# A change to a kernel

A Trainium2 kernel in raw Bass. Each change is traced through the code before it is run; then its result is given, and at the end why.

## The inputs

From the reference program:

~~~python
D_MODEL = 1024
BATCH = 1
SEQ = 256
DEPTH = 2
DEC_BATCH = 8
DEC_SEQ = 8
PAST_LEN = 1024
PAGE_SIZE = 128
HEAD_DIM = 64
N_MIX_HEADS = D_MODEL // HEAD_DIM
A_HEADS = 6
B_HEADS = 5
C_HEADS = N_MIX_HEADS - A_HEADS - B_HEADS
C_DK = 64
C_DV = HEAD_DIM
D_MIX = (A_HEADS + B_HEADS) * HEAD_DIM + C_HEADS * C_DV
D_FF = 2816
MOBA_BLOCK = 256
MOBA_TOPK = 3
MOBA_Q_BLOCK = 16
FOX_Q_BLOCK = 128
HGRN_CHUNK = 64
ROPE_THETA = 10000.0
FOX_BIAS_INIT = 2.0
EPS = 1e-6
NEG_BIG = -1e30
IN_SPLIT_SIZES = (A_HEADS * HEAD_DIM,) * 3 + (B_HEADS * HEAD_DIM,) * 3 + (B_HEADS,) + (C_HEADS * C_DK, C_HEADS * C_DK, C_HEADS * C_DV, C_HEADS * C_DV)
D_IN = sum(IN_SPLIT_SIZES)
kernel_name = 'hymba_moba_fox_hgrn2_macaron_step'
~~~

The reference program's inputs, by name, type and shape:

~~~text
x_prompt: float32 [1, 256, 1024]
x_sample: float32 [8, 8, 1024]
cache_moba_k: float32 [2, 80, 128, 6, 64]
cache_moba_v: float32 [2, 80, 128, 6, 64]
cache_fox_k: float32 [2, 80, 128, 5, 64]
cache_fox_v: float32 [2, 80, 128, 5, 64]
cache_fox_logf: float32 [2, 80, 128, 5]
state_hgrn: float32 [2, 8, 5, 64, 64]
page_table: int32 [8, 8]
norm_ffn1_g: float32 [2, 1024]
ffn1_w_gate: float32 [2, 1024, 2816]
ffn1_w_up: float32 [2, 1024, 2816]
ffn1_w_down: float32 [2, 2816, 1024]
norm_mix_g: float32 [2, 1024]
w_in: float32 [2, 1024, 3397]
fox_f_bias: float32 [2, 5]
hgrn_lb_logits: float32 [2, 320]
hgrn_norm_g: float32 [2, 64]
w_out: float32 [2, 1024, 1024]
norm_ffn2_g: float32 [2, 1024]
ffn2_w_gate: float32 [2, 1024, 2816]
ffn2_w_up: float32 [2, 1024, 2816]
ffn2_w_down: float32 [2, 2816, 1024]
norm_final_g: float32 [1024]
~~~

## The kernel

This version passes the check below. Parts that the changes do not touch are left out, as marked.

~~~python
import itertools
from contextlib import ExitStack
import numpy as np
import concourse.bass as bass
from concourse import mybir
F32 = mybir.dt.float32
F32R = mybir.dt.float32r
I32 = mybir.dt.int32
U32 = mybir.dt.uint32
ALU = mybir.AluOpType
ACT = mybir.ActivationFunctionType
AX = mybir.AxisListType
ds = bass.ds
D, SEQ, DEPTH, DB, DS = 1024, 256, 2, 8, 8
PAST, PAGE = 1024, 128
HD, AH, BH, CH = 64, 6, 5, 5
FF = 2816
NS = DB * DS
NT = SEQ + NS
KT_D = D // 128
FT = FF // 128
NPG = PAST // PAGE
NPOOL = DB * NPG * 5 // 4
# ... lines 24 to 27 left out
AW, BW = AH * HD, BH * HD
NH = AH + BH
# ... lines 30 to 34 left out
for _n, _w in (("qa", AW), ("ka", AW), ("va", AW), ("qf", BW), ("kf", BW), ("vf", BW), ("ff", BH),
               ("qc", BW), ("fc", BW), ("ic", BW), ("gc", BW)):
# ... lines 37 to 39 left out
TILES, T = [], {}
for _n in ("qa", "qf", "ka", "kf", "ff", "qc", "fc", "gc", "va", "vf", "ic"):
    T[_n] = len(TILES)
    if _n == "ff":
        TILES += [_col[_n]]
    elif _n in ("qa", "ka", "va", "qf", "kf", "vf"):
        TILES += [_col[_n] + 128 * j for j in range(3)]
    else:
# ... lines 48 to 53 stand in the diff
HEADS5 = [(0, 0), (0, 1), (1, 0), (1, 1), (2, 1)]
ORD = [0, 2, 1, 3, 4]
HCOL = [0, 64, 128, 192, 320]
GU, DOWN, WIN, WOUT = FT // 2, 6, WIN_CHUNKS // 2, 4
OFF = {"ffn1": 0, "down1": GU, "win": GU + DOWN, "wout": GU + DOWN + WIN,
       "ffn2": GU + DOWN + WIN + WOUT, "down2": 2 * GU + DOWN + WIN + WOUT}
USES = 2 * GU + 2 * DOWN + WIN + WOUT
# ... lines 61 to 68 left out
def constants():
# ... lines 70 to 112 left out
    for e, (g, at) in enumerate(((0, 0), (0, 8), (1, 0), (1, 8), (0, 16))):
# ... lines 114 to 119 left out
GROUP_ROWS = (32, 32, 32, 16)
# ... lines 121 to 123 left out
def ring_units():
    order = []
    for L in range(DEPTH):
        order += [(L, "keys", 0, u) for u in range(3)]
        for i in range(BLOCKS):
# ... lines 129 to 139 left out
            if i == END0 + 3:
                order += [(L, "states", j) for j in range(3)]
# ... lines 142 to 149 left out
UNIT = {name: n for n, name in enumerate(ring_units())}
# ... lines 151 to 180 left out
def trunk(nc, a, outs):
    ctx = ExitStack()
    with ctx:
# ... lines 184 to 194 left out
        fb = sb("fb", [BH, DEPTH])
        pages = sb("pages", [1, DB * NPG], I32)
        past = sb("past", [128, DEPTH * BH * DB * NPG])
        qz = sb("qz", [128, DB, 8, 32])
        ncn = sb("ncn", [BH, NT + 64])
        tokn = sb("tokn", [NS, BH])
# ... lines 201 to 203 left out
        tmp = [sb(f"tmp{j}", [128, NT]) for j in range(4)]
# ... lines 205 to 224 left out
        P = sb("P", [128, 32 * NT + 64])
        pt = lambda n: P[:, n * NT:(n + 1) * NT]
        ROW_AT = [384 * n for n in (0, 2, 1, 3, 4)]
        p3 = lambda n: P[:, n * NT:(n + 3) * NT].rearrange("p (j t) -> p j t", j=3)
        tokp = sb("tokp", [128, 2, 5 * 384])
        toks = sb("toks", [128, 5 * 384])
# ... lines 231 to 237 left out
        states = sb("states", [128, 3, DB, 64])
# ... lines 239 to 247 left out
        page_column = b[0][0:DB * NPG, 0:1 + DEPTH].bitcast(I32)
        past_logf = [b[1 + l][0:DB * NPG, 0:PAGE * BH] for l in range(DEPTH)]
        x_rows = [P[:, n * D:(n + 1) * D] for n in range(3)]
        q_decayed = tmp[0][:, 0:192].rearrange("p (j t) -> p j t", j=3)
        state_decay = tmp[0][:, 192:216].rearrange("p (j t) -> p j t", j=3)
        a_samples = tmp[1][0:NS, :].rearrange("p (h t) -> p h t", h=CH)
        prompt_state = tmp[3][:, 0:192].rearrange("p (j t) -> p j t", j=3)
        mixed = P[:, T["va"] * NT:(T["va"] + 8) * NT].rearrange("p (j t) -> p j t", j=8)
# ... lines 256 to 261 left out
        scaled = [tokp[0:ROWS, n // 2, 768 * (n % 2):768 * (n % 2) + 256] for n in range(NBLK)]
        new_scaled = toks[0:ROWS, 0:NS]
        past_of = past[:, :].rearrange("p (l h b g) -> p l b g h", l=DEPTH, h=BH, b=DB)
        newb = b[4][0:NS, 0:DB * ROWS].rearrange("p (b c) -> p b c", b=DB)
        spread_values = [x[0:NS, 0:512] for x in (b[0], P[:, T["qc"] * NT:], P[:, T["fc"] * NT:], b[3], b[2])]
# ... lines 267 to 290 left out
        win_ready, win_used = sem("win_ready"), sem("win_used")
        rot_ready, roped = sem("rot_ready"), sem("roped")
        qf_scaled = sem("qf_scaled")
        z_ready, z_exp, lf_ready = sem("z_ready"), sem("z_ln"), sem("lf_ready")
        rows_turned, rows_copied_dve, rows_copied_act = sem("rows_turned"), sem("rows_copied_dve"), sem("rows_copied_act")
# ... lines 296 to 299 left out
        rec_sigmoids_ready, rec_qk_ready, rec_logf_ready = (sem(n) for n in ("rec_sigmoids_ready", "rec_qk_ready", "rec_logf_ready"))
# ... lines 301 to 303 left out
        spread_values_ready, sample_states_done, states_in = (sem(n) for n in ("spread_values_ready", "sample_states_done", "states_in"))
        prompt_state_ready, prompt_state_copied, state_products_ready = (sem(n) for n in ("prompt_state_ready", "prompt_state_copied", "state_products_ready"))
        k_in = [sem(f"k_in{j}") for j in range(4)]
        v_in = [sem(f"v_in{j}") for j in range(NPG)]
# ... lines 308 to 325 left out
        out_tok, out_st = sem("out_tok"), sem("out_state")
# ... lines 327 to 340 left out
        def _(sp):
            def fill(s, use, parts):
                sp.wait_ge(split_done[s], use + 1)
                for n, (dst, src) in enumerate(parts):
                    ins = sp.dma_start(dst, src)
                    ins.then_inc(raw_in[s], 16 if len(parts) == 2 else 32)
            def gu_chunk(f, L, i):
                u = L * USES + OFF[f"ffn{f + 1}"] + i
                for s, w in ((0, wg[f]), (1, wu[f])):
                    fill(s, u, [(raw[s][:, :, :], gu_v(w)[:, ds(L * 8, 8), ds(i * 256, 256)])])
            def down_chunks(f, L):
                wdv = wd[f].rearrange("l (k p) n -> p (l k) n", p=128)
                with sp.Fori(0, 2) as m:
                    for n in range(6):
                        dp, kk = divmod(n, 3)
                        nk = 8 if kk < 2 else FT - 16
                        fill(n % 2, L * USES + OFF[f"down{f + 1}"] + m * 3 + n // 2,
                             [(raw[n % 2][:, 0:nk, :], wdv[:, ds(L * FT + kk * 8, nk), ds(m * 512 + dp * 256, 256)])])
            def wout_chunks(L, m):
                u = L * USES + OFF["wout"] + m
                rows = lambda r0, n: a["w_out"][ds(L, 1), r0:r0 + n, ds(m * 256, 256)]
                fill(0, u, [(raw[0][:, 0:5, :], rows(0, 640).rearrange("l (k p) n -> p (l k) n", p=128))])
                sp.wait_ge(split_done[1], u + 1)
                sp.dma_start(raw[1][0:64, 0, :], rows(640, 64).rearrange("l p n -> (l p) n")).then_inc(wout_in, 16)
                fill(1, u, [(raw[1][64:128, 0, :], rows(960, 64).rearrange("l p n -> (l p) n")),
                            (raw[1][:, 1:3, :], rows(704, 256).rearrange("l (k p) n -> p (l k) n", p=128))])
            sp.dma_start(K[:, 0:128], a["consts"][:, 0:128]).then_inc(ident_in, 16)
            xp = a["x_prompt"].rearrange("b (n p) d -> (b n) p d", p=128)
            for n in range(2):
                sp.dma_start(x_rows[n], xp[n]).then_inc(x_in[n], 16)
            sp.dma_start(x_rows[2][0:NS, :], a["x_sample"].rearrange("b t d -> (b t) d")).then_inc(x_in[2], 16)
            gu_chunk(0, 0, 0)
            sp.dma_start(pages[:, :], a["page_table"].rearrange("(o b) n -> o (b n)", o=1)).then_inc(page_table_in, 16)
            sp.dma_start(K[:, 128:], a["consts"][:, 128:]).then_inc(tables_in, 16)
            sp.wait_ge(page_table_in, 16)
            for L in range(DEPTH):
                with sp.Fori(1, GU) as i:
# ... lines 378 to 380 left out
                for c in range(WIN_CHUNKS):
                    s = c % 2
                    fill(s, L * USES + OFF["win"] + c // 2,
                         [(raw[s][:, :, 128 * j:128 * j + 128],
                           winv[:, ds(L * 8, 8), TILES[2 * c + j]:TILES[2 * c + j] + 128]) for j in range(min(2, WIN_TILES - 2 * c))])
                kmv = a["cache_moba_k"].rearrange("l n p h d -> p (l n) (h d)")
                kfv = a["cache_fox_k"].rearrange("l n p h d -> p (l n) (h d)")
                def key_page(q, pg):
                    Q, s = L * DB + q, pg % 4
                    if q == 0 and pg < 4:
                        for w in range(2):
                            sp.wait_ge(split_done[w], L * USES + OFF["wout"] + 1)
                    else:
                        block, a_ = divmod(Q * NPG + pg - 4, 2)
                        sp.wait_ge(keys_turned, 3 * block + 2 + a_)
# ... lines 396 to 425 stand in the diff
                for j, (hs, p0) in enumerate(((0, 0), (2, 0), (4, 64))):
                    nh = 2 - p0 // 64
                    sp.dma_start(outs["hgrn_state_prompt"][ds(L, 1), 0, hs:hs + nh, :, :].rearrange("l h d e -> (l h d) e"),
                                 prompt_state[p0:128, j, :]).then_inc(out_st, 16)
                    sp.dma_start(outs["hgrn_state_sample"][ds(L, 1), :, hs:hs + nh, :, :].rearrange("l b h d e -> (l h d) b e"),
                                 states[p0:128, j, :, :]).then_inc(out_st, 16)
                sp.wait_ge(keys_turned, (L + 1) * BLOCKS * 3)
                for m in range(4):
                    wout_chunks(L, m)
                with sp.Fori(0, GU) as i:
# ... lines 436 to 438 left out
                for s, w in ((0, wg[0]), (1, wu[0])):
                    fill(s, L * USES + USES, [(raw[s][:, :, :], gu_v(w)[:, ds(nl * 8, 8), 0:256])])
            for n in range(3):
                sp.wait_ge(y_copied, 2 * (n + 1))
                rows = 128 if n < 2 else NS
                dst = outs["y_prompt"].rearrange("b (n p) d -> (b n) p d", p=128)[n] if n < 2 else \
                    outs["y_sample"].rearrange("b t d -> (b t) d")
                sp.dma_start(dst, P[0:rows, n * 1024:(n + 1) * 1024]).then_inc(f_out, 16)
            sp.wait_ge(f_out, 48)
            sp.wait_ge(out_tok, 10 * 16 * DEPTH)
            sp.wait_ge(out_st, 6 * 16 * DEPTH)
            for s in range(2):
                sp.wait_ge(raw_in[s], 32 * (DEPTH * USES + 1))
        @block.gpsimd
        def _(pool):
# ... lines 454 to 464 left out
            for L in range(DEPTH):
                def add_past(i):
                    q, n = divmod(i, NBLK)
                    if i < 2:
                        pool.wait_ge(pads_cleared, L + 1)
                    else:
                        pool.wait_ge(keys_turned, 3 * (L * BLOCKS + i - 1))
                    pg = 2 * (n % 2)
                    pool.tensor_copy(key_pages[:, pg:pg + 2, AW + BW:AW + BW + BH], past_of[:, L, q, 2 * n:2 * n + 2, :]).then_inc(past_in, 1)
                def load_values(q, half):
                    for pg in range(4 * half, 4 * half + 4):
                        pool.wait_ge(values_used, (L * DB + q) * NPG + pg + 1)
# ... lines 477 to 486 stand in the diff
                add_past(2)
                for i in range(BLOCKS):
                    q, n = divmod(i, NBLK)
                    if i + 3 < BLOCKS:
                        add_past(i + 3)
# ... lines 492 to 494 left out
        def _(act):
# ... lines 496 to 510 left out
            def silu(n, j):
                act.wait_ge(gate_scaled, n + 3)
                act.activation(tmp[j][:, :], tmp[j][:, :], ACT.Silu).then_inc(silu_done, 1)
            def gate_up(f, L, i):
                u = L * USES + OFF[f"ffn{f + 1}"] + i
# ... lines 516 to 519 left out
            def ffn(f, L, after):
                w0 = L * 3 + 2 * f
                u0 = L * USES + OFF[f"ffn{f + 1}"]
# ... lines 523 to 530 left out
                u0 = L * USES + OFF[f"down{f + 1}"]
# ... lines 532 to 537 left out
            with nc.allow_non_contiguous_dma(reason="small parameters"):
                for l in range(DEPTH):
                    for w, name in enumerate(("norm_ffn1_g", "norm_mix_g", "norm_ffn2_g")):
# ... lines 541 to 558 left out
            for L in range(DEPTH):
                ffn(0, L, xh)
                hi(1, L * USES + OFF["win"])
                norm(L * 3 + 1)
                def copy_rows(m):
                    g, tt = divmod(m, 3)
                    r = 128 if tt < 2 else NS
                    act.wait_ge(rows_turned, L * 15 + m + 1)
                    act.activation(tok(tt)[0:r, ROW_AT[g]:ROW_AT[g] + 384], PS[0:r, 7, 0:384], ACT.Copy).then_inc(rows_copied_act, 1)
                of = lambda n: b[n][:, :].rearrange("p (j t) -> p j t", j=3)
                for c in range(2, WIN_CHUNKS):
                    hi(c % 2, L * USES + OFF["win"] + c // 2, 8, 256 if c < WIN_CHUNKS - 1 else 128)
# ... lines 571 to 601 stand in the diff
                    bank = ring_bank(L, "keys", i, u)
                    act.wait_ge(keys_turned, (L * BLOCKS + i) * 3 + u + 1)
                    if L * BLOCKS + i >= 2:
                        act.wait_ge(block_scores_done, L * BLOCKS + i - 1)
                    act.activation(keys_t[i % 2][:, 4 * u:4 * u + 4, :], PS[:, bank, :].rearrange("p (j c) -> p j c", j=4), ACT.Copy).then_inc(read_act[bank], 1)
                def block_exp(i):
                    q, n = divmod(i, NBLK)
                    Q = L * DB + q
# ... lines 610 to 620 left out
                def block_factors(q):
# ... lines 622 to 626 left out
                    if q == 0:
                        act.wait_ge(out_tok, (L + 1) * 160)
# ... lines 629 to 675 left out
                def rec_rstd():
                    for j in range(3):
                        bank = ring_bank(L, "squares", j)
                        act.wait_ge(rec_mean_squares_ready, L * 3 + j + 1)
                        act.activation(b[3][:, j * NT:(j + 1) * NT], PS[:, bank, 0:NT], ACT.Ln, bias=cst("eps"), scale=1.0 / HD).then_inc(read_act[bank], 1)
# ... lines 681 to 722 left out
                hi(0, L * USES + OFF["wout"], 5)
                act.wait_ge(outputs_copied, (L + 1) * DB)
                act.activation(oh[:, :, SEQ:NT], mixed[:, :, SEQ:NT], ACT.Copy).then_inc(out_hi_ready, 1)
                for p in range(4):
                    u = L * USES + OFF["wout"] + p
# ... lines 728 to 735 left out
        def _(dve):
# ... lines 737 to 739 left out
            def give(s, n=1):
                dve.sem_inc(s, n)
            def lo(s, use, nk=8, w=256):
                dve.wait_ge(hi_done[s], use + 1)
                dve.tensor_tensor(wlo[s][:, 0:nk, 0:w], raw[s][:, 0:nk, 0:w], whi[s][:, 0:nk, 0:w].bitcast(F32), ALU.subtract).then_inc(split_done[s], 1)
# ... lines 745 to 747 left out
            def low(w, k, hs, ls):
                dve.wait_ge(xh_ready, w * KT_D + k + 1)
                dve.scalar_tensor_tensor(ls[:, k, :], xt(k), gains[:, w * 8 + k:w * 8 + k + 1], hs[:, k, :].bitcast(F32),
                                         ALU.mult, ALU.subtract).then_inc(xl_ready, 1)
            def square(k):
                link(dve.tensor_tensor(tmp[2][:, :], xt(k), xt(k), ALU.mult))
                link(dve.tensor_tensor(sqsum[:, :], sqsum[:, :], tmp[2][:, :], ALU.add))
# ... lines 755 to 766 left out
            def ffn(f, L, after):
                w0 = L * 3 + 2 * f
                u0 = L * USES + OFF[f"ffn{f + 1}"]
                def gate(i, j):
                    tile_done(dve, j, gate_ready, L * 2 * GU + f * GU + i, 0, u0 + i)
                    dve.tensor_tensor(tmp[j][:, :], PS[:, j, 0:NT], rstd[:, :], ALU.mult).then_inc(gate_scaled, 1)
                def up(i, j):
# ... lines 774 to 776 left out
                    dve.tensor_tensor(tmp[2 + j][:, :], tmp[j][:, :], PS[:, 2 + j, 0:NT], ALU.mult).then_inc(up_used, 1)
                    dve.wait_ge(up_used, n + 3)
                    hs, ls = hh[:, ds(i * 2 + j, 1), :], hl[:, ds(i * 2 + j, 1), :]
# ... lines 780 to 782 left out
                    dve.tensor_tensor(ls, t, hs.bitcast(F32), ALU.subtract).then_inc(h_done, 1)
                def gate_up(i):
                    gate(i, 0)
                    gate(i, 1)
                    lo(0, u0 + i + 1)
                    up(i, 0)
                    up(i, 1)
                if f == 1:
                    dve.wait_ge(out_tok, L * 10 * 16 + 10 * 16)
                    dve.wait_ge(out_st, L * 96 + 96)
                lo(1, u0)
# ... lines 794 to 797 left out
                with dve.Fori(1, GU) as i:
                    ch.enter(i - 1, 4)
                    lo(1, u0 + i)
# ... lines 801 to 804 left out
                u0 = L * USES + OFF[f"down{f + 1}"]
                for n in range(12):
                    lo((n + 1) % 2, u0 + (n + 1) // 2)
                    if n % 3 == 2:
                        accumulate(w0 + 1, n // 3, 0.5, n % 2, u0 + n // 2, after)
                give(sqsum_ready)
            for s, n in ((split_done[0], 1), (split_done[1], 1), (w_free[0], 1), (w_free[1], 1), (gate_scaled, 2), (up_used, 2), (acc_used, 4),
                         (win_used, 4), (values_used, NPG)):
                give(s, n)
# ... lines 814 to 827 left out
            give(x_ready, KT_D)
            dve.wait_ge(gains_turned, 1)
            link(dve.tensor_copy(gains[:, :], PS[:, 6, 0:DEPTH * 24 + 8]))
            give(gains_ready)
            lo(0, 0)
# ... lines 833 to 837 left out
            give(sqsum_ready)
            G = DB * NPG
            lft, later = tok(0)[:, 0:640], tok(1)[:, 0:640]
            l4 = lambda x: x.rearrange("p (l h b g) -> p (l h b) g", l=DEPTH, h=BH, b=DB)
            def later_pages():
# ... lines 843 to 846 left out
                for pg in range(NPG - 2, -1, -1):
                    link(dve.tensor_tensor(l4(later)[:, :, pg:pg + 1], l4(later)[:, :, pg + 1:pg + 2], l4(lft)[:, :, pg + 1:pg + 2], ALU.add))
                give(later_pages_ready)
            def past_sums():
# ... lines 851 to 853 left out
                give(past_sums_copied)
# ... lines 855 to 863 left out
            for L in range(DEPTH):
                ffn(0, L, (xh, xl))
                lo(1, L * USES + OFF["win"])
# ... lines 867 to 869 left out
                def rope(n):
                    sc = SCALE if n < 3 else 1.0
                    dve.wait_ge(rot_ready, L * 6 + n + 1)
                    t1, t2 = tmp[2 * (n % 2)], tmp[2 * (n % 2) + 1]
                    link(dve.scalar_tensor_tensor(t1[:, :], pt(ROPED[n]), sc, cst("cos"), ALU.mult, ALU.mult))
                    link(dve.scalar_tensor_tensor(t2[:, :], PS[:, 4 + n % 2, 0:NT], sc, cst("sin"), ALU.mult, ALU.mult))
                    dve.tensor_tensor(pt(ROPED[n]), t1[:, :], t2[:, :], ALU.add).then_inc(roped, 1)
                z, e1, e2 = (tmp[j][0:BH, :] for j in range(3))
                def forget_logits():
                    dve.wait_ge(roped, L * 6 + 6)
                    link(dve.tensor_scalar(z, pt(T["ff"])[0:BH, :], fb[:, L:L + 1], None, ALU.add))
                    dve.scalar_tensor_tensor(e1, z, -1.0, z, ALU.mult, ALU.max).then_inc(z_ready, 1)
                def forget_exps():
                    dve.wait_ge(z_exp, L * 2 + 1)
                    dve.tensor_scalar(e2, e2, 1.0, None, ALU.add).then_inc(z_ready, 1)
                def forget_logs():
                    dve.wait_ge(z_exp, L * 2 + 2)
                    link(dve.scalar_tensor_tensor(pt(T["ff"])[0:BH, :], z, 0.0, e1, ALU.min, ALU.subtract))
                    dve.tensor_tensor_scan(ncn[:, 0:NT], cst("reset")[0:BH, :], pt(T["ff"])[0:BH, :], 0.0, ALU.mult, ALU.subtract).then_inc(lf_ready, 1)
                def copy_rows(m):
                    g, tt = divmod(m, 3)
                    r = 128 if tt < 2 else NS
                    dve.wait_ge(rows_turned, L * 15 + m + 1)
                    dve.tensor_copy(tok(tt)[0:r, ROW_AT[g]:ROW_AT[g] + 384], PS[0:r, 6, 0:384]).then_inc(rows_copied_dve, 1)
                def copy_forget():
                    dve.wait_ge(forget_turned, L + 1)
                    ch.mark(dve.tensor_copy(tokf[:, 0:2, :], PS[:, 5, 0:16].rearrange("p (t c) -> p t c", t=2)[:, :, 0:BH]))
                    ch.mark(dve.tensor_copy(tokf[0:NS, 2, :], PS[0:NS, 5, 16:16 + BH]))
                    ch.mark(dve.tensor_copy(tokn[:, :], PS[0:NS, 5, 24:24 + BH]))
                    ch.catch_up()
                    give(forget_copied)
                def new_mask():
                    nm = cst("newmask")[0:NS, :].rearrange("p (b o t) -> p b o t", b=DB, o=1)
                    ch.mark(dve.tensor_copy(newb[:, :, :].rearrange("p b (h t) -> p b h t", t=DS), nm.to_broadcast([NS, DB, ROWS // DS, DS])))
                def new_forget():
                    ch.catch_up()
                    for h, n, row in ((0, 2, 64), (4, 1, 80), (2, 2, 96)):
                        v = newb[:, :, row:row + 8 * n].rearrange("p b (h t) -> p b h t", t=DS)
                        ch.mark(dve.tensor_tensor(v, v, tokn[:, h:h + n].rearrange("p (a h o) -> p a h o", a=1, o=1).to_broadcast([NS, DB, n, DS]), ALU.add))
                def decode_queries():
                    dve.wait_ge(qf_scaled, L + 1)
                    dve.wait_ge(roped, L * 6 + 6)
                    queries = P[:, 0:6 * NT].rearrange("p (j t) -> p j t", j=6)[:, :, SEQ:NT].rearrange("p j (b t) -> p j b t", t=DS)
                    half = slice(0, 64), slice(64, 128)
                    turned = lambda r, j0, at: qz[r, :, j0, at:at + DS].rearrange("p b j t -> p j b t")
                    ch.mark(dve.tensor_copy(turned(half[0], slice(0, 8, 2), 0), queries[half[0], 1:5]))
                    ch.mark(dve.tensor_copy(turned(half[1], slice(0, 8, 2), 8), queries[half[1], 1:5]))
                    ch.mark(dve.tensor_copy(turned(half[0], slice(1, 6, 4), 16), queries[half[0], 0:6:5]))
                    ch.mark(dve.tensor_copy(turned(half[1], slice(3, 4), 16), queries[half[1], 0:1]))
                    ch.catch_up()
                    give(decode_queries_ready)
                def mask_new_scores():
                    dve.wait_ge(new_scores_ready, L * 2 + 2)
                    ch.catch_up()
                    nbv = newb[:, :, :].rearrange("p b (j c) -> p b j c", c=16)[:, :, 0:7:2, :].rearrange("p b j c -> p j b c")
                    ch.mark(dve.tensor_tensor(nbv, nbv, PS[0:NS, 4, :].rearrange("p (j b c) -> p j b c", j=4, b=DB), ALU.add))
                    nbv = newb[:, :, 16:80].rearrange("p b (j c) -> p b j c", j=2)[:, :, :, 0:8]
                    ch.mark(dve.tensor_tensor(nbv, nbv, PS[0:NS, 5, 0:128].rearrange("p (b j c) -> p b j c", b=DB, j=2), ALU.add))
                    nbv = newb[:, :, 80:88]
                    ch.mark(dve.tensor_tensor(nbv, nbv, PS[0:NS, 5, 128:192].rearrange("p (b c) -> p b c", b=DB), ALU.add))
                    ch.catch_up()
                    give(new_scores_masked)
                def copy_new_scores():
                    dve.wait_ge(new_scores_turned, L + 1)
                    link(dve.tensor_copy(new_row_all[:, :, :], PS[0:ROWS, 4, :].rearrange("p (b c) -> p b c", b=DB)))
                    link(dve.tensor_reduce(minus_max[:, :, NBLK], new_row_all[:, :, :], AX.X, ALU.max, negate=True))
# ... lines 936 to 942 stand in the diff
                    link(dve.tensor_tensor(g3, g3, V(2), ALU.mult))
                def rec_keys(j):
                    dve.wait_ge(rec_logf_ready, L * 3 + 3)
                    t = pt(T["fc"] + j)
                    ch.mark(dve.tensor_scalar(t, t, lbt[:, L, 3 + j:4 + j], None, ALU.mult))
                    ch.mark(dve.tensor_tensor_scan(V(2)[:, j, :], cst("reset"), V(0)[:, j, :], 0.0, ALU.mult, ALU.add))
                def projected(t):
                    c, j = divmod(t, 2)
                    u = L * USES + OFF["win"] + c // 2
                    if t == WIN_TILES - 1:
                        dve.wait_ge(w_free[c % 2], u + 2)
                    else:
                        tile_done(dve, j, win_ready, L * (WIN_CHUNKS - 1) + c, c % 2, u)
# ... lines 956 to 1013 stand in the diff
                    bank = ring_bank(L, "keys", i, u)
                    dve.wait_ge(keys_turned, (L * BLOCKS + i) * 3 + u + 1)
                    if L * BLOCKS + i >= 2:
                        dve.wait_ge(block_scores_done, L * BLOCKS + i - 1)
                    dve.tensor_copy(keys_t[i % 2][:, 4 * u:4 * u + 4, :], PS[:, bank, :].rearrange("p (j c) -> p j c", j=4)).then_inc(read_dve[bank], 1)
                copy_rows(12)
                copy_keys(0, 1)
                copy_rows(14)
                rec_keys(2)
                ch.mark(dve.memset(a_samples[:, :, :], 0.0))
                ch.catch_up()
                give(rec_qk_ready)
# ... lines 1026 to 1064 left out
                def copy_outputs(q):
# ... lines 1066 to 1076 left out
                    give(outputs_copied)
# ... lines 1078 to 1108 left out
                def take_diagonal():
# ... lines 1110 to 1122 left out
                    give(level_products_taken)
                def take(n):
# ... lines 1125 to 1129 left out
                    for hf, (a0, a1) in enumerate(((0, 2), (2, 5))):
# ... lines 1131 to 1141 left out
                    give(level_products_taken)
# ... lines 1143 to 1152 left out
                def level_factors(l):
# ... lines 1154 to 1158 left out
                    give(level_factors_ready)
                def end_logs():
# ... lines 1161 to 1164 left out
                    give(decay_logs_ready)
# ... lines 1166 to 1198 left out
                def sample_states():
                    for j in range(3):
# ... lines 1201 to 1203 left out
                        dve.tensor_tensor(states[r, j, :, :], states[r, j, :, :], PS[r, bank, :].rearrange("p (b e) -> p b e", b=DB), ALU.add).then_inc(read_dve[bank], 1)
                    for j in range(3):
                        dve.wait_ge(*was_read(L, "states", j))
# ... lines 1207 to 1281 left out
                for p in range(4):
                    u = L * USES + OFF["wout"] + p
                    lo(1, u, 3)
                    lo(0, u + 1, 5 if p < 3 else 8)
                    accumulate(L * 3 + 2, p, 1.0, 1, u, (xh, xl))
                give(sqsum_ready)
# ... lines 1288 to 1299 left out
        def _(te):
            ident = cst("ident")
            def dense(out, wslot, cols, rhs, ktiles, start, stop, x_ready=None):
                hs, ls = rhs
                last = None
                for n, (kt, at, r) in enumerate(ktiles):
                    if x_ready is not None:
                        te.wait_ge(x_ready[0], x_ready[1] + n + 1)
                    for m, (w, x) in enumerate(((whi, hs), (wlo, hs), (whi, ls))):
# ... lines 1309 to 1317 left out
            def ffn(f, L):
# ... lines 1319 to 1321 left out
                u0 = L * USES + OFF[f"ffn{f + 1}"]
# ... lines 1323 to 1338 left out
                u0 = L * USES + OFF[f"down{f + 1}"]
# ... lines 1340 to 1366 left out
            G = DB * NPG
            def turn_past():
                te.wait_ge(past_logf_in, 32)
                for l in range(DEPTH):
                    for h in range(BH):
                        last = te.transpose(PS[:, 4 + l, h * G:(h + 1) * G], past_logf[l].rearrange("p (k h) -> p h k", h=BH)[:, h, :], ident[0:G, 0:G])
# ... lines 1373 to 1379 left out
            for L in range(DEPTH):
                ffn(0, L)
                def rotate(n):
                    te.wait_ge(win_used, L * 32 + 4 + ROPED[n] + 1)
                    if n >= 2:
                        te.wait_ge(roped, L * 6 + n - 1)
                    te.matmul(PS[:, 4 + n % 2, 0:NT], cst("perm"), pt(ROPED[n]), start=True, stop=True).then_inc(rot_ready, 1)
                def turn_rows(m):
                    g, tt = divmod(m, 3)
                    t0 = T[ROW_GROUPS[g]]
                    if g == 0:
                        te.wait_ge(roped, L * 6 + 6)
                    else:
                        te.wait_ge(win_used, L * 32 + 4 + t0 + 3)
                    if m >= 2:
                        te.wait_ge(rows_copied_act if m % 2 else rows_copied_dve, L * (7 if m % 2 else 8) + m // 2)
                    settle(te)
                    r = 128 if tt < 2 else NS
                    for j in range(3):
                        at = (t0 + j) * NT + tt * 128
                        last = te.transpose(PS[0:r, 6 + m % 2, 128 * j:128 * j + 128], P[:, at:at + r], ident)
                    last.then_inc(rows_turned, 1)
                def turn_forget():
# ... lines 1403 to 1405 left out
                    for tt in range(3):
                        at, r = T["ff"] * NT + tt * 128, 128 if tt < 2 else NS
                        te.transpose(PS[0:r, 5, 8 * tt:8 * tt + BH], P[0:BH, at:at + r], ident[0:BH, 0:BH])
                    te.transpose(PS[0:NS, 5, 24:24 + BH], ncn[:, SEQ:NT], ident[0:BH, 0:BH]).then_inc(forget_turned, 1)
                def new_scores():
# ... lines 1411 to 1413 left out
                    new_keys = lambda pr: pt(T["ka"] + pr)[:, SEQ:NT]
# ... lines 1415 to 1419 left out
                def turn_new_scores():
                    te.wait_ge(new_scores_masked, L + 1)
                    for b_ in range(DB):
                        last = te.transpose(PS[0:ROWS, 4, 64 * b_:64 * b_ + 64], newb[:, b_, :], ident[0:NS, 0:NS])
                    last.then_inc(new_scores_turned, 1)
                for t in range(WIN_TILES):
                    c, j = divmod(t, 2)
                    if j == 0:
                        chunk(c % 2, L * USES + OFF["win"] + c // 2)
                    te.wait_ge(win_used, L * 32 + t + 1)
                    dense(PS[:, t % 4, 0:NT], c % 2, slice(128 * j, 128 * j + 128), (xh, xl),
                          [(k, k, ALLR) for k in range(KT_D)], True, True,
                          (xl_ready, (L * 3 + 1) * KT_D) if t == 0 else None).then_inc(w_free[c % 2] if j or t == WIN_TILES - 1 else win_ready, 1)
                    if t == 0:
                        norm(L * 3 + 1)
                    if t == 3 and L == 0:
# ... lines 1436 to 1453 stand in the diff
                        turn_rows(8)
# ... lines 1455 to 1461 stand in the diff
                        te.wait_ge(*was_read(*PREVIOUS[name]))
                    settle(te)
                    return ring_bank(*name)
                def turn_keys(i, u):
                    q, n = divmod(i, NBLK)
                    bank = ring(L, "keys", i, u)
                    for j in range(4):
                        a_, pr = divmod(4 * u + j, 6)
                        pg = 2 * n + a_
                        if j == 0 or pr == 0:
                            te.wait_ge(k_in[pg % 4], ((L * DB + q) * 2 + pg // 4) * 32 + 32)
                        if u == 0 and j == 0:
                            te.wait_ge(past_in, L * BLOCKS + i + 1)
                        last = te.transpose(PS[:, bank, 128 * j:128 * j + 128], key_pages[:, pg % 4, 128 * pr:128 * pr + 128], ident)
                    last.then_inc(keys_turned, 1)
                turn_rows(12)
                turn_rows(13)
                for u in range(3):
                    turn_keys(0, u)
                turn_rows(14)
                def block_scores(i):
# ... lines 1483 to 1489 left out
                    o = [PS[32 * g:32 * g + w, 3 + n % 2, 256 * (n // 2):256 * (n // 2) + 256] for g, w in enumerate(GROUP_ROWS)]
                    k = keys_t[i % 2][:, :, :].rearrange("p (a j) c -> p j a c", a=2)
                    for m in range(2):
                        for g, w in enumerate(GROUP_ROWS):
# ... lines 1494 to 1507 left out
                def values(q):
# ... lines 1509 to 1512 left out
                    groups = [slice(32 * g, 32 * g + w) for g, w in enumerate(GROUP_ROWS)]
                    for pg in range(NPG):
                        te.wait_ge(v_in[pg], Q * 32 + 32)
                        for g, c in enumerate(GROUP_PAIR):
                            te.matmul(PS[groups[g], bank, 0:128], weight_cols[:, pg, groups[g]], value_pages[:, pg, c:c + 128], start=pg == 0, stop=False, skip_group_check=True)
                        for g, (c, to) in enumerate(GROUP_REST):
                            last = te.matmul(PS[groups[g], bank, to:to + 64], weight_cols[:, pg, groups[g]], value_pages[:, pg, c:c + 64], start=False, stop=False, skip_group_check=True)
                        last.then_inc(values_used, 1)
                    new_value = lambda c: toks[0:NS, c + (384 if c < AW else 3 * 384 - AW):]
                    for g, c in enumerate(GROUP_PAIR):
                        te.matmul(PS[groups[g], bank, 0:128], weight_cols[0:NS, NPG, groups[g]], new_value(c)[:, 0:128], start=False, stop=True, skip_group_check=True)
                    for g, (c, to) in enumerate(GROUP_REST):
                        last = te.matmul(PS[groups[g], bank, to:to + 64], weight_cols[0:NS, NPG, groups[g]], new_value(c)[:, 0:64], start=False, stop=True, skip_group_check=True)
# ... lines 1526 to 1532 left out
                def prompt_scores(h):
                    hf = h % 2
                    r = slice(64 * hf, 64 * hf + 64)
                    qt, kt = pt(T["qa"] + h // 2), pt(T["ka"] + h // 2)
                    if h:
                        te.wait_ge(prompt_scores_read, L * NH + h)
                    for t in range(2):
                        out = PS[:, 5, 128 * t:128 * t + 128 * (t + 1)]
                        last = te.matmul(out, qt[r, 128 * t:128 * t + 128], kt[r, 0:128 * (t + 1)], start=True, stop=h < AH)
                        if h >= AH:
                            e = h - AH
                            last = te.matmul(out, ident[0:BH, e:e + 1].to_broadcast([BH, 128]), ncn[:, 0:128 * (t + 1)], start=False, stop=True)
                    last.then_inc(prompt_scores_ready, 1)
                def turn_probs(n):
                    te.wait_ge(prompt_probs_ready, L * 2 * NH + 2 * n + 2)
                    if n == 0:
                        te.wait_ge(rows_copied_dve, L * 8 + 8)
                        te.wait_ge(rows_copied_act, L * 7 + 7)
# ... lines 1551 to 1568 left out
                def products(n):
# ... lines 1570 to 1579 left out
                    for at, h in enumerate(ORD):
# ... lines 1581 to 1583 left out
                        if n == 0:
                            kk, qq = pt(T["fc"] + j)[r, :], pt(T["qc"] + j)[r, :]
# ... lines 1586 to 1633 left out
                def rec_state_sums():
                    te.wait_ge(states_in, L * 48 + 48)
# ... lines 1636 to 1735 left out
OUTS = [("y_prompt", (1, SEQ, D)), ("y_sample", (DB, DS, D)),
# ... lines 1737 to 1742 left out
def kernel(**inputs):
# ... lines 1744 to 1751 left out
    outs = {n: nc.dram_tensor("out_" + n, s, F32, kind="ExternalOutput").ap() for n, s in OUTS}
# ... lines 1753 to 1755 left out
~~~

## The check

Each version is built for the chip and then run in the instruction-level simulator with its race detector on. The run must end, and the outputs must be finite and agree with the reference within bounds. A version can fail by a data race, a semaphore race, a deadlock, NaN or inf, wrong values, a read of memory that it has not written, or a refusal by the build. The simulator fills memory that was never written with NaN and refuses most reads of bytes that still belong to an earlier tile.

## Change 1, to the kernel above

~~~diff
--- before.py
+++ after.py
@@ -48,6 +48,9 @@
         TILES += [_col[_n] + _THIRD[j] for j in range(3)]
 WIN_TILES = len(TILES)
 WIN_CHUNKS = (WIN_TILES + 1) // 2
+TOKEN_OUTS = (("moba_k_prompt", "moba_k_sample", AW), ("moba_v_prompt", "moba_v_sample", AW),
+              ("fox_k_prompt", "fox_k_sample", BW), ("fox_v_prompt", "fox_v_sample", BW))
+KEY_OUTS, VALUE_OUTS = (0, 2), (1, 3)
 ROW_GROUPS = ("ka", "kf", "va", "vf", "ic")
 ROPED = [T["qa"] + j for j in range(3)] + [T["ka"] + j for j in range(3)]
 HEADS = [(h // 2, h % 2) for h in range(AH + BH)]
@@ -396,30 +399,37 @@
                     page = sp.value_load(pages[0:1, q * NPG + pg:q * NPG + pg + 1], min_val=0, max_val=NPOOL - 1)
                     sp.dma_start(key_pages[:, s, 0:AW], kmv[:, ds(page + L * NPOOL, 1), :].rearrange("p a c -> p (a c)")).then_inc(k_in[s], 16)
                     sp.dma_start(key_pages[:, s, AW:AW + BW], kfv[:, ds(page + L * NPOOL, 1), :].rearrange("p a c -> p (a c)")).then_inc(k_in[s], 16)
-                for pg in range(4):
-                    key_page(0, pg)
-                for j in range(3):
-                    if j == 0:
-                        sp.wait_ge(win_used, L * 32 + 36)
-                    hs = [0, 2, 3][j]
-                    sp.dma_start(states[:, j, :, :],
-                                 a["state_hgrn"][ds(L, 1), :, hs:hs + 2, :, :].rearrange("l b h d e -> (l h d) b e")
-                                 ).then_inc(states_in, 16)
+                def store_tokens(groups):
+                    for g in groups:
+                        op, os, w = TOKEN_OUTS[g]
+                        pv = outs[op].rearrange("l b (n p) h d -> p (l b n) (h d)", p=128)
+                        sv = outs[os].rearrange("l b t h d -> l (b t) (h d)")
+                        sp.dma_start(pv[:, ds(L * 2, 2), :], tokp[:, 0:2, g * 384:g * 384 + w]).then_inc(out_tok, 16)
+                        sp.dma_start(sv[ds(L, 1), :, :].rearrange("l t c -> (l t) c"), toks[0:NS, g * 384:g * 384 + w]).then_inc(out_tok, 16)
+                def load_states():
+                    sp.wait_ge(win_used, L * 32 + 36)
+                    for j, hs in enumerate((0, 2, 3)):
+                        sp.dma_start(states[:, j, :, :],
+                                     a["state_hgrn"][ds(L, 1), :, hs:hs + 2, :, :].rearrange("l b h d e -> (l h d) b e")
+                                     ).then_inc(states_in, 16)
                 sp.wait_ge(forget_copied, L + 1)
-                sp.wait_ge(rows_copied_dve, L * 8 + 8)
-                sp.wait_ge(rows_copied_act, L * 7 + 7)
-                for g, (op, os, w) in enumerate((("moba_k_prompt", "moba_k_sample", AW), ("moba_v_prompt", "moba_v_sample", AW),
-                                                 ("fox_k_prompt", "fox_k_sample", BW), ("fox_v_prompt", "fox_v_sample", BW))):
-                    pv = outs[op].rearrange("l b (n p) h d -> p (l b n) (h d)", p=128)
-                    sv = outs[os].rearrange("l b t h d -> l (b t) (h d)")
-                    sp.dma_start(pv[:, ds(L * 2, 2), :], tokp[:, 0:2, g * 384:g * 384 + w]).then_inc(out_tok, 16)
-                    sp.dma_start(sv[ds(L, 1), :, :].rearrange("l t c -> (l t) c"), toks[0:NS, g * 384:g * 384 + w]).then_inc(out_tok, 16)
+                sp.wait_ge(rows_copied_dve, L * 8 + 3)
+                sp.wait_ge(rows_copied_act, L * 7 + 3)
+                store_tokens(KEY_OUTS)
                 sp.dma_start(outs["fox_logf_prompt"].rearrange("l b (n p) h -> p (l b n) h", p=128)[:, ds(L * 2, 2), :],
                              tokf[:, 0:2, :]).then_inc(out_tok, 16)
                 sp.dma_start(outs["fox_logf_sample"].rearrange("l b t h -> l (b t) h")[ds(L, 1), :, :].rearrange("l t h -> (l t) h"),
                              tokf[0:NS, 2, :]).then_inc(out_tok, 16)
-                for q in range(DB):
-                    for pg in range(4 if q == 0 else 0, NPG):
+                for pg in range(6):
+                    key_page(0, pg)
+                load_states()
+                sp.wait_ge(rows_copied_dve, L * 8 + 6)
+                sp.wait_ge(rows_copied_act, L * 7 + 6)
+                for pg, g in zip((6, 7), VALUE_OUTS):
+                    key_page(0, pg)
+                    store_tokens((g,))
+                for q in range(1, DB):
+                    for pg in range(NPG):
                         key_page(q, pg)
                 sp.wait_ge(prompt_state_copied, L + 1)
                 sp.wait_ge(sample_states_done, L + 1)
@@ -477,10 +487,10 @@
                         page = pool.value_load(pages[0:1, q * NPG + pg:q * NPG + pg + 1], min_val=0, max_val=NPOOL - 1)
                         pool.dma_start(value_pages[:, pg, 0:AW], vmv[:, ds(page + L * NPOOL, 1), :].rearrange("p a c -> p (a c)")).then_inc(v_in[pg], 16)
                         pool.dma_start(value_pages[:, pg, AW:AW + BW], vfv[:, ds(page + L * NPOOL, 1), :].rearrange("p a c -> p (a c)")).then_inc(v_in[pg], 16)
+                add_past(0)
+                add_past(1)
                 pool.wait_ge(win_used, L * 32 + 36)
                 settle(pool)
-                add_past(0)
-                add_past(1)
                 load_values(0, 0)
                 load_values(0, 1)
                 pool.memset(a_blocks[:, :, :], 0.0).then_inc(products_cleared, 1)
@@ -571,31 +581,37 @@
                     if c == 7:
                         act.wait_ge(win_used, L * 32 + 4 + 6)
                         act.activation(p3(T["qf"]), p3(T["qf"]), ACT.Copy, scale=SCALE).then_inc(qf_scaled, 1)
-                    if c == 10:
+                    if c == 9:
                         act.wait_ge(z_ready, L * 2 + 1)
                         act.activation(tmp[2][0:BH, :], tmp[1][0:BH, :], ACT.Exp, scale=-1.0).then_inc(z_exp, 1)
+                        act.wait_ge(z_ready, L * 2 + 2)
+                        act.activation(tmp[1][0:BH, :], tmp[2][0:BH, :], ACT.Ln).then_inc(z_exp, 1)
+                    if c == 10:
                         copy_rows(1)
                         copy_rows(3)
                     if c == 11:
-                        act.wait_ge(z_ready, L * 2 + 2)
-                        act.activation(tmp[1][0:BH, :], tmp[2][0:BH, :], ACT.Ln).then_inc(z_exp, 1)
                         copy_rows(5)
+                        act.wait_ge(win_used, L * 32 + 4 + 16)
+                        act.activation(of(1), p3(T["qc"]), ACT.Sigmoid).then_inc(rec_sigmoids_ready, 1)
                     if c == 12:
                         if L == 0:
                             act.wait_ge(lb_diff, 1)
                             act.activation(lbt[:, 1, 0:3], lbt[:, 1, 0:3], ACT.Sigmoid).then_inc(lb_sig, 1)
                         act.wait_ge(win_used, L * 32 + 4 + 19)
-                        act.activation(of(1), p3(T["qc"]), ACT.Sigmoid).then_inc(rec_sigmoids_ready, 1)
                         ch.link(act.activation(of(3), p3(T["fc"]), ACT.Sigmoid))
                         act.activation(p3(T["fc"]), p3(T["fc"]), ACT.Sigmoid, scale=-1.0).then_inc(rec_sigmoids_ready, 1)
-                    if c == 13:
                         act.wait_ge(win_used, L * 32 + 4 + 22)
                         act.activation(of(2), p3(T["gc"]), ACT.Sigmoid).then_inc(rec_sigmoids_ready, 1)
-                    if c == 14:
+                    if c == 13:
                         act.wait_ge(lower_bounds_ready, 1)
                         for j in range(3):
                             act.activation(b[0][:, j * NT:(j + 1) * NT], b[3][:, j * NT:(j + 1) * NT], ACT.Ln,
                                            bias=lbt[:, L, j:j + 1], scale=lbt[:, L, 3 + j:4 + j]).then_inc(rec_logf_ready, 1)
+                    if c == 14:
+                        copy_rows(7)
+                copy_rows(9)
+                copy_rows(11)
+                copy_rows(13)
                 for m in (7, 9, 11, 13):
                     copy_rows(m)
                 def copy_keys(i, u):
@@ -936,7 +952,7 @@
                     give(new_max_ready)
                 q3, g3, k3 = p3(T["qc"]), p3(T["gc"]), p3(T["fc"])
                 def rec_queries():
-                    dve.wait_ge(rec_sigmoids_ready, L * 3 + 2)
+                    dve.wait_ge(rec_sigmoids_ready, L * 3 + 1)
                     ch.mark(dve.tensor_tensor(q3, q3, V(1), ALU.mult))
                 def rec_gates():
                     dve.wait_ge(rec_sigmoids_ready, L * 3 + 3)
@@ -956,58 +972,59 @@
                     dve.tensor_tensor(pt(t), PS[:, t % 4, 0:NT], rstd[:, :], ALU.mult).then_inc(win_used, 1)
                 for t in range(WIN_TILES):
                     projected(t)
-                    if t in (9, 11, 13):
-                        rope(t - 9)
-                    if t == 17:
-                        copy_rows(0)
-                    if t == 25:
-                        rec_queries()
-                    if t == 27:
-                        rec_gates()
-                    if t % 2 == 1 and t // 2 + 2 < WIN_CHUNKS:
-                        c = t // 2 + 2
-                        lo(c % 2, L * USES + OFF["win"] + c // 2, 8, 256 if c < WIN_CHUNKS - 1 else 128)
                     if t == 3 and L == 0:
                         later_pages()
                     if t == 7 and L == 0:
                         past_sums()
                     if t == 11 and L == 0:
                         lower_bounds()
-                    if t in (9, 11, 13):
-                        rope(t - 8)
+                    if 9 <= t < 15:
+                        rope(t - 9)
                     if t == 15:
                         forget_logits()
+                    if t == 16:
+                        forget_exps()
                     if t == 17:
-                        forget_exps()
+                        forget_logs()
+                        copy_rows(0)
                     if t == 18:
                         copy_rows(2)
+                        decode_queries()
                     if t == 19:
-                        forget_logs()
                         copy_rows(4)
+                        new_mask()
                     if t == 20:
-                        new_mask()
+                        copy_forget()
                     if t == 21:
-                        decode_queries()
+                        new_forget()
                     if t == 22:
-                        copy_forget()
+                        mask_new_scores()
                     if t == 23:
-                        new_forget()
                         if L == 0:
                             dve.wait_ge(lb_sig, 1)
                             link(dve.tensor_scalar(lbt[:, :, 3:6], lbt[:, :, 0:3], -1.0, 1.0, ALU.mult, ALU.add))
                             give(lower_bounds_ready)
+                        rec_queries()
+                    if t == 24:
+                        copy_new_scores()
                     if t == 25:
-                        mask_new_scores()
+                        rec_gates()
+                    if t == 26:
+                        copy_rows(6)
+                        rec_keys(0)
+                    if t == 27:
+                        copy_rows(8)
+                    if t % 2 == 1 and t // 2 + 2 < WIN_CHUNKS:
+                        c = t // 2 + 2
+                        lo(c % 2, L * USES + OFF["win"] + c // 2, 8, 256 if c < WIN_CHUNKS - 1 else 128)
                     if t == 27:
                         link(dve.memset(key_pages[:, :, AW + BW:], 0.0))
                         give(pads_cleared)
-                        copy_new_scores()
-                        copy_rows(6)
                     if t == 28:
-                        copy_rows(8)
+                        copy_rows(10)
                     if t == 29:
-                        rec_keys(0)
-                        copy_rows(10)
+                        rec_keys(1)
+                give(win_used)
                 give(win_used)
                 rec_keys(1)
                 def copy_keys(i, u):
@@ -1436,18 +1453,18 @@
                         turn_past()
                     if t == 7 and L == 0:
                         sum_past()
-                    if t in (9, 11, 13):
+                    if 9 <= t < 15:
                         rotate(t - 9)
-                        rotate(t - 8)
-                    if t in (16, 17, 18):
-                        turn_rows(2 * t - 32)
-                        turn_rows(2 * t - 31)
-                    if t == 21:
+                    if 17 <= t < 20:
+                        turn_rows(2 * t - 34)
+                        turn_rows(2 * t - 33)
+                    if t == 20:
                         turn_forget()
-                    if t == 23:
+                    if t == 22:
                         new_scores()
+                    if t == 24:
+                        turn_new_scores()
                     if t == 26:
-                        turn_new_scores()
                         turn_rows(6)
                         turn_rows(7)
                     if t == 27:
@@ -1455,7 +1472,8 @@
                     if t == 28:
                         turn_rows(9)
                         turn_rows(10)
-                turn_rows(11)
+                    if t == 29:
+                        turn_rows(11)
                 te.wait_ge(win_used, L * 32 + 36)
                 def ring(*name):
                     if PREVIOUS[name]:
~~~

### Trace

1. Hunks in order.
 - Constants: adds `TOKEN_OUTS`, `KEY_OUTS`, `VALUE_OUTS`.
 - Sync queue: stores keys and logf first, then key pages 0 to 5, states, then pages 6 and 7 interleaved with value stores. Touches `key_pages`, `states`, `tokp`, `toks`, `out_tok`, `k_in`.
 - Pool: `add_past(0)` and `add_past(1)` move before the `win_used` wait.
 - ACT: the exp/ln pair moves to c == 9, sigmoids and logs move earlier, `copy_rows(7)` goes to c == 14, and `copy_rows(9)`, `(11)`, `(13)` follow the loop. The old `for m in (7, 9, 11, 13)` loop stays as context.
 - DVE: `rec_queries` waits for one sigmoid instead of two. The per-tile schedule is rewritten, `rec_keys(1)` is added at t == 29, and a second `give(win_used)` is added while the old one and the old `rec_keys(1)` remain.
 - TensorE: rotations run one per tile for 9 to 14, row turns at 17 to 19, `turn_forget` at 20, `new_scores` at 22, `turn_new_scores` at 24, `turn_rows(11)` at 29.

2. Tile numbers: qa 0, qf 3, ka 6, kf 9, ff 12, qc 13, fc 16, gc 19, va 22, vf 25, ic 28, so WIN_TILES = 31 and WIN_CHUNKS = 16. `win_used` starts at 4, so tile t is out at 5 + t in layer 0.

3. Sync queue: do the early pages hang? Pages 0 to 3 take the `split_done` branch. Page 4 has block 0, a_ 0, and waits `keys_turned` >= 2; page 5 waits 3; pages 6 and 7 wait 5 and 6. `turn_keys(0, 0..2)` needs only pages 0 to 3 (n = 0 uses pages 0 and 1). `turn_keys(1, .)` uses pages 2 and 3. No cycle in the printed waits. `out_tok` per layer: 4 + 2 + 4 = 10, matching `(L + 1) * 160`.

4. Are the stored key rows complete? Keys are groups 0 and 1, m 0 to 5: DVE copies 0, 2, 4 (count 3), ACT copies 1, 3, 5 (count 3). Waits of `L * 8 + 3` and `L * 7 + 3` cover them. Values are m 6 to 11, hence 6 and 6. `ROW_AT` = 0, 768, 384, 1152, 1536, so `TOKEN_OUTS[1]` at column 384 is group 2, va. In layer 0 these counts are right provided each row is copied once.

5. Schedule of z: DVE t == 15 gives `z_ready` 1, ACT c == 9 takes Exp, DVE t == 16 waits `z_exp` 1 and gives 2, ACT takes Ln, DVE t == 17 reads it. Tile 16 needs only chunk 8, already split. It proceeds.

6. Row turns: at tile 17 TensorE turns 0 and 1; DVE copies 0 at 17 and ACT copies 1 at c == 10. `turn_rows(2)` waits DVE count 1, `turn_rows(5)` waits ACT count 2. `turn_rows(6)` waits `win_used` 29, tile 24, while tile 26 has been issued. `turn_rows(9)` waits 32, tile 27, and ACT count 4, from `copy_rows(7)` at c == 14. `turn_rows(11)` waits ACT 5 and `turn_rows(13)` waits ACT 6. All can be met.

7. Scores: `new_scores` at 22 follows `copy_forget` at DVE 20 and `decode_queries` at 18. `turn_new_scores` at 24 waits `new_scores_masked`, given at DVE 22, and `copy_new_scores` is at DVE 24. The deciding waits inside `new_scores` are partly left out; the printed ones close. `rec_queries` reads V(1), and the first sigmoid now is `of(1)`, so count 1 suffices.

8. ACT after the loop: how often is each row copied? New calls: 1, 3, 5, 7, 9, 11, 13, giving 7. Then the retained loop does 7, 9, 11, 13 again, giving 11 per layer against `L * 7`. The second `copy_rows(7)` waits `rows_turned` >= 8, already met. It reads bank 7, which by now holds turn 13 or whatever follows, and writes `tok(1)[0:128, 384:768]`, the va rows. The store of va waits `rows_copied_act` >= 6, reached at `copy_rows(11)`, and the DMA reads `tokp[:, 0:2, 384:768]`. The `rows_copied_act` wait alone does not order that read against the second `copy_rows(7)` write. The bytes written are wrong (group 4, tile 1, instead of group 2).

9. DVE: `rec_keys(1)` runs at t == 29 and again after the loop. It multiplies `pt(T["fc"] + 1)` in place by `lbt`, with `ch.mark` and no `catch_up` in between. The body of `ch.mark` is left out, but `link` and `catch_up` are what the code uses where order is needed. Between the two lie `projected(30)`, whose wait is on `w_free`, and two `give` calls. No wait on the first multiply appears. The Trainium skill, on VectorE's DRAIN, says that it does not make a same-engine read-after-write safe, though one intervening DVE op removed staleness in its measurement. Whatever the race verdict, the key factor is scaled twice, which is a wrong value.

10. `win_used`: 4 + 31 + 2 = 37 after layer 0, against `L * 32 + 36`. A wait for 36 can be met by both sequencer increments before tile 30's tensor_tensor lands; in layer 1 every threshold is one too low, so TensorE can overwrite PS bank t % 4 before its read. This is a semaphore fault and also a source of further races. With `rows_copied_act` at 11 entering layer 1, `L * 7 + m // 2` is met early as well.

11. Pool: `add_past` waits `pads_cleared`, given at DVE t == 27 after the memset; the moved calls stay ordered, and their writes touch only the pad columns.

12. Weighing: no printed wait yields a hang. The repeated copies and repeated `rec_keys(1)` give unordered accesses within layer 0, before any output can be compared. The value error would appear only at the end, and the ambiguous `win_used` wait is the nearest rival. The forecast is a data race, with the repeated in-place `rec_keys(1)` and the repeated `copy_rows(7)` as its likeliest sites.

Verdict before the run: it fails with a data race (chance of passing: 2 in 100).

### Result

The version failed with a semaphore race.

~~~text
SemaphoreRace: Pool (I-3281) waits for semaphore $143 win_used >= 36, which can be met by DVE (I-8476) (incremented it to 33), DVE (I-8480) (incremented it to 34), DVE (I-8485) (incremented it to 35), DVE (I-8486) (incremented it to 36) and also by DVE (I-8476) (incremented it to 33), DVE (I-8480) (incremented it to 34), DVE (I-8486) (incremented it to 36), DVE (I-8487) (incremented it to 37): on hardware the wait may pass after either.
~~~

## Trying a fix

Step 10 found this fault: the second `give(win_used)` makes 37, so Pool's wait for 36 can count gives I-8486 and I-8487 without tile 30's I-8485. Steps 8 and 9 found the same slip in ACT's retained row loop and the second `rec_keys(1)`; each duplicate has to go.

~~~diff
--- before.py
+++ after.py
@@ -613,6 +613,4 @@
                 copy_rows(11)
                 copy_rows(13)
-                for m in (7, 9, 11, 13):
-                    copy_rows(m)
                 def copy_keys(i, u):
                     bank = ring_bank(L, "keys", i, u)
@@ -1026,6 +1024,4 @@
                         rec_keys(1)
                 give(win_used)
-                give(win_used)
-                rec_keys(1)
                 def copy_keys(i, u):
                     bank = ring_bank(L, "keys", i, u)
~~~

With one give, `win_used` reaches 4 + 31 + 1 = 36 only when tile 30's product is counted, and each layer adds 32 again. ACT copies seven rows, DVE eight, and each key factor is scaled once. The new order of tiles, stores and pages closes in every printed wait. The remaining risk is a hidden wait or shared buffer in `new_scores`, `turn_forget` or the block work that relied on the old schedule, which weighs little. Chance of passing: 88 in 100.

The patched version passed the check.

The pass confirms that one `give(win_used)` restores a total the waits can tell apart; the patched version was not run on a chip. The patch cures the fault and keeps the new schedule and early `rec_keys(1)` at t == 29, giving up only leftover duplicates. The hunk for ACT's row loop and the deletion of the second `rec_keys(1)` were not tested alone, so neither is proven necessary by the run.

## Why change 1 failed

The message shows two sets of increments that meet one wait. An increment that a wait for at least a count did not count is safe if it is ordered after the wait, or after the increments that the wait counted. The second give is ordered neither after Pool's wait nor after the completion of tile 30's product, I-8485, so it can stand in for it. The PSUM page of the Trainium skill adds that a sequencer-only increment can fire while earlier engine work is in flight. Before the change a single give made each layer's total exactly its threshold, so no increment could be absent. A chip could be harmed too (not run): waiters could proceed before tile 30 lands.

The trace in hindsight. Step 10 had the fault and the arithmetic right: "A wait for 36 can be met by both sequencer increments before tile 30's tensor_tensor lands". Step 12 went wrong by ranking it below the repeated `rec_keys(1)` and `copy_rows(7)` without ordering the three sites.

The printed code orders them. The second `rec_keys(1)` stands after both gives. The second `copy_rows(7)` stands after `copy_rows(13)`, which needs `turn_rows(13)`, and TensorE reaches that only past its own `te.wait_ge(win_used, L * 32 + 36)`. Both favoured sites therefore come behind the ambiguous count. Step 9 also left its race open while noting the intervening work of `projected(30)`; its firm result was a double scaling, a wrong value. Step 12 then listed the repeated `rec_keys(1)` among unordered accesses as if that race were settled.

Step 11 looked at Pool but skipped the wait the message names. The repeated copies and the double scaling are further faults by the code, shown by no run; the patched version has neither.

To carry over. When a moved schedule leaves an old `give` beside a new one, total the semaphore at each waiter. A total above the threshold is harmless if each extra increment is ordered after the wait or after the increments that the wait counted. If one is ordered after neither, name the increment that can be absent, and place that wait in program order against the other faults before ranking them.
